# A change to a kernel

A Trainium2 kernel in Tile. Each change is traced through the code before it is run; then its result is given, and at the end why.

## The inputs

From the reference program:

~~~python
D_MODEL = 1024
BATCH = 1
SEQ = 256
DEPTH = 2
N_MIXERS = 2
RET_HEADS = 4
RET_QK_DIM = D_MODEL // RET_HEADS
RET_V_DIM = 2 * RET_QK_DIM
RET_CHUNK = 128
RET_IN_DIM = 2 * RET_HEADS * RET_QK_DIM + 2 * RET_HEADS * RET_V_DIM
NSA_HEADS = 16
NSA_GROUPS = 4
NSA_HPG = NSA_HEADS // NSA_GROUPS
NSA_HEAD_DIM = D_MODEL // NSA_HEADS
NSA_KV_DIM = NSA_GROUPS * NSA_HEAD_DIM
NSA_IN_DIM = D_MODEL + 6 * NSA_KV_DIM + 3 * NSA_HEADS
CMP_BLOCK = 32
CMP_STRIDE = 16
CMP_HIDDEN = 256
SEL_BLOCK = 64
SEL_TOP = 16
WINDOW = 512
Q_BLOCK = 128
FORCED_SCORE = 1e4
INVALID_SCORE = -1.0
D_FF = 2816
FFN_RES = 0.5
DN_ALPHA = (2 * DEPTH) ** 0.25
DN_BETA = (8 * DEPTH) ** -0.25
LN_EPS = 1e-5
GN_EPS = 1e-6
NEG_INF = -1e30
ADA_GAIN = 0.1
N_RET_LAYERS = (DEPTH + 1) // 2
N_NSA_LAYERS = DEPTH // 2
kernel_name = 'hybrid_retention_nsa_macaron_deepnorm'
_drawn_inputs = setup_inputs
def setup_inputs(seed: int = 0) -> dict:
    key = jax.random.key(seed)
    ks = jax.random.split(key, 20)
    def w(k, shape, fan_in, gain=1.0):
        return jax.random.normal(k, shape, jnp.float32) * (gain * fan_in ** -0.5)
    D = D_MODEL
    dh = NSA_HEAD_DIM
    return {
        'x': jax.random.normal(ks[0], (BATCH, SEQ, D), jnp.float32),
        'c': jax.random.normal(ks[1], (BATCH, D), jnp.float32),
        'ada_w': w(ks[2], (DEPTH, D, 9 * D), D, ADA_GAIN),
        'ada_b': 0.01 * jax.random.normal(ks[3], (DEPTH, 9 * D), jnp.float32),
        'ln_g': 1.0 + 0.02 * jax.random.normal(ks[4], (DEPTH, 3, D), jnp.float32),
        'ln_b': 0.02 * jax.random.normal(ks[5], (DEPTH, 3, D), jnp.float32),
        'ffn_w_in': w(ks[6], (DEPTH, 2, D, 2 * D_FF), D),
        'ffn_w_out': w(ks[7], (DEPTH, 2, D_FF, D), D_FF, DN_BETA),
        'ret_w_in': w(ks[8], (N_RET_LAYERS, D, RET_IN_DIM), D),
        'ret_w_out': w(ks[9], (N_RET_LAYERS, RET_HEADS * RET_V_DIM, D), RET_HEADS * RET_V_DIM, DN_BETA),
        'nsa_w_in': w(ks[10], (N_NSA_LAYERS, D, NSA_IN_DIM), D),
        'nsa_w_out': w(ks[11], (N_NSA_LAYERS, D, D), D, DN_BETA),
        'nsa_pe_k': 0.1 * jax.random.normal(ks[12], (N_NSA_LAYERS, CMP_BLOCK, dh), jnp.float32),
        'nsa_pe_v': 0.1 * jax.random.normal(ks[13], (N_NSA_LAYERS, CMP_BLOCK, dh), jnp.float32),
        'nsa_ck_w1': w(ks[14], (N_NSA_LAYERS, CMP_BLOCK * dh, CMP_HIDDEN), CMP_BLOCK * dh),
        'nsa_ck_w2': w(ks[15], (N_NSA_LAYERS, CMP_HIDDEN, dh), CMP_HIDDEN),
        'nsa_cv_w1': w(ks[16], (N_NSA_LAYERS, CMP_BLOCK * dh, CMP_HIDDEN), CMP_BLOCK * dh),
        'nsa_cv_w2': w(ks[17], (N_NSA_LAYERS, CMP_HIDDEN, dh), CMP_HIDDEN),
    }
def setup_inputs(seed=0):
    import zlib
    import numpy as np
    out = dict(_drawn_inputs(seed))
    spreads = {}
    factors = {'ada_b': 6.242, 'nsa_pe_k': 8.0, 'nsa_pe_v': 5.138, 'nsa_ck_w1': 3.168, 'nsa_ck_w2': 3.226}
    for name, (base, spread) in spreads.items():
        noise = np.random.default_rng([zlib.crc32(name.encode()), seed]).standard_normal(out[name].shape)
        drawn = base * np.exp(spread * noise) if base else spread * noise
        out[name] = jnp.asarray(drawn.astype(out[name].dtype))
    for name, factor in factors.items():
        out[name] = (out[name] * factor).astype(out[name].dtype)
    return out
~~~

## The kernel

This version passes the check below. Parts that the changes do not touch are left out, as marked.

~~~python
from contextlib import ExitStack
import numpy as np
import concourse.bass as bass
import concourse.tile as tile
from concourse import mybir
from concourse._compat import with_exitstack
F32 = mybir.dt.float32
F32R = mybir.dt.float32r
AF = mybir.ActivationFunctionType
ALU = mybir.AluOpType
AX = mybir.AxisListType
PSUM = bass.MemoryType.PSUM
DRAM = bass.MemoryType.DRAM
P = 128
D = 1024
KT = D // P
SEQ = 256
DFF = 2816
NF = DFF // P
CH = 2048
RH, RQK, RV = 4, 256, 512
NH, NG, DH = 16, 4, 64
HPG = NH // NG
NCMP, CMPB = 15, 32
HID = 256
NEG = -1e30
FAR = 1e33
ALPHA = float((2 * 2) ** 0.25)
# ... lines 29 to 32 left out
AHEAD = 2
FAR_AHEAD = 3
VCOLS = 1536
def stream_plan():
    plan = []
    def ffn(l, f):
        first = l == 0 and f == 0
        done = 0
        for i in range(NF):
            if not (first and i < NHEAD):
                plan.append(("in", l, f, i))
            elif i < KT:
                plan.append(("in0", l, f, i))
            while done < NF // 2 - TAIL and 2 * done + 3 <= i and not (first and i < NHEAD):
                plan.append(("out", l, f, done))
                done += 1
        plan.extend(("out", l, f, j) for j in range(done, NF // 2))
    ffn(0, 0)
    plan += [("rv", 0, 0), ("rv", 0, 1), ("rg", 0, 0), ("rg", 0, 1), ("rq", 0), ("rk", 0), ("rq", 1), ("rk", 1)]
    for h in range(1, RH):
        if h > 1:
            plan += [("rq", h), ("rk", h)]
        plan += [("rv", h, 0), ("rv", h, 1), ("rg", h, 0), ("rg", h, 1), ("ro", 2 * h - 2), ("ro", 2 * h - 1)]
# ... lines 56 to 63 stand in the diff
PLAN = stream_plan()
WHERE = {c: n for n, c in enumerate(PLAN)}
@with_exitstack
def tile_model(ctx, tc, io):
    nc = tc.nc
    V, A, G, T = nc.vector, nc.scalar, nc.gpsimd, nc.tensor
    const = ctx.enter_context(tc.tile_pool(name="const", bufs=1))
    wpool = ctx.enter_context(tc.tile_pool(name="wpool", bufs=2))
    work = ctx.enter_context(tc.tile_pool(name="work", bufs=2))
    psm = ctx.enter_context(tc.tile_pool(name="psm", bufs=4, space=PSUM))
    psy = ctx.enter_context(tc.tile_pool(name="psy", bufs=4, space=PSUM))
    dram = ctx.enter_context(tc.tile_pool(name="dram", bufs=1, space=DRAM))
    def bank(name, pool=None):
        pool = pool or psm
        return pool.tile([P, 512], F32, name=name, tag="y" if pool is psy else "m")
    def t4(name, shape=(P, D), dtype=F32):
        return work.tile(list(shape), dtype, name=name, tag="t4", bufs=7)
    def row_of(src, offset, name):
        r = t4(name)
        nc.sync.dma_start(r, bass.AP(tensor=src.tensor, offset=src.offset + offset, ap=[[0, P], [1, D]]))
        return r
    adab = const.tile([P, 2, 72], F32, name="adab")
    A.dma_start(adab, io["ada_b"])
    mhalf = const.tile([P, 1], F32, name="mhalf")
    G.memset(mhalf, -0.5)
    warm = const.tile([P, 1], F32, name="warm")
    A.activation(warm, mhalf, AF.Silu)
    cb = const.tile([P, D], F32, name="cb")
    nc.sync.dma_start(cb, bass.AP(tensor=io["c"].tensor, offset=io["c"].offset, ap=[[0, P], [1, D]]))
    A.activation(cb, cb, AF.Silu)
# ... lines 94 to 97 left out
    x_dram = [dram.tile([P, 2, D], F32, name=f"x_dram{s}") for s in range(5)]
    r_dram = [dram.tile([3 * KT, P], F32, name=f"r_dram{s}") for s in range(6)]
    def rstd_of(var, eps, name):
        r = work.tile([P, 1], F32, name=name, tag="rstd", bufs=4)
        G.tensor_scalar(r, var, eps, 1.0, op0=ALU.add, op1=ALU.mult)
        G.tensor_tensor(r, r, mhalf, op=ALU.pow)
# ... lines 104 to 110 left out
    ada_at, ada_tiles = [0], []
    def ada_fetch():
        l, m, k = ada_order[ada_at[0]]
        ada_at[0] += 1
        w = wpool.tile([P, D], F32, name="ada_w", tag="ada", bufs=3)
        nc.sync.dma_start(w, io["ada_w"][l, m, k])
        ada_tiles.append((l, m, k, w))
    def ada_run():
        l, m, k, w = ada_tiles.pop(0)
        u = m * KT + k
        V.scalar_tensor_tensor(w, w, 1.0, cb, op0=ALU.mult, op1=ALU.mult, accum_out=mod[:, l, u:u + 1])
# ... lines 122 to 127 left out
    ada_plan = [0, 0, 0, 0]
    def tick(at):
        n0, u0, n1, u1 = ada_plan
        while ada_tiles:
            ada_run()
        if n0 <= at < n1:
            upto = u0 - (u0 - u1) * (at - n0 + 1) // (n1 - n0)
            while ada_at[0] < min(upto, len(ada_order)):
# ... lines 136 to 143 left out
    def to_rows(s, first, n):
        def run():
            ps = bank(f"psr{s}_{first}")
            T.transpose(ps[:n * KT, :P], cols[:, s, first:first + n].rearrange("p a b -> p (a b)"), ident)
            r = work.tile([2 * KT, P], F32, name="rows", tag="rows", bufs=2)
            A.activation(r[:n * KT], ps[:n * KT, :P], AF.Copy)
            later.append([1, lambda: nc.sync.dma_start(r_dram[s][first * KT:(first + n) * KT], r[:n * KT])])
# ... lines 151 to 174 left out
        G.tensor_scalar(g, g, 1.0, rw, op0=ALU.add, op1=ALU.mult)
# ... lines 176 to 184 left out
    def prefetch(upto, vcols=VCOLS):
        while split[0] <= min(upto, len(PLAN) - 1):
            n = split[0]
            fetch(n)
            raw = raws.pop(n)
            hi = wpool.tile([P, CH], F32R, name="wh", tag="wh", bufs=5)
            lo = wpool.tile([P, CH], F32R, name="wl", tag="wl", bufs=5)
            for a in range(0, CH, CH if n else CH // 2):
                cs = slice(a, a + (CH if n else CH // 2))
                A.activation(hi[:, cs], raw[:, cs], AF.Copy)
            for e, a, b in ((V, 0, vcols), (G, vcols, CH)):
                e.tensor_tensor(lo[:, a:b], raw[:, a:b], hi[:, a:b].bitcast(F32), op=ALU.subtract)
            chunks[n] = (hi, lo)
            split[0] += 1
    def get(key, n=SEQ, ahead=AHEAD, vcols=VCOLS, far=FAR_AHEAD):
        at = WHERE[key]
        prefetch(at + ahead, vcols)
        tick(at)
        if far:
            fetch(split[0] - 1 + far)
        return [x.rearrange("p (k n) -> p k n", n=n) for x in chunks.pop(at)]
# ... lines 206 to 219 left out
    def out_side(y, t, half, w, j, f, first, last):
        (hi, lo), (fh, fl) = w, f
        cs = slice(half * 512, half * 512 + 512)
# ... lines 223 to 227 left out
        G.tensor_scalar(hi, x, 1.0, 0.0, op0=ALU.mult, op1=ALU.add)
        G.tensor_tensor(lo, x, hi.bitcast(F32), op=ALU.subtract)
    def split_psum(hi, lo, ps):
        A.activation(hi, ps, AF.Copy)
        return V.tensor_tensor(lo, ps, hi.bitcast(F32), op=ALU.subtract)
    class Parts:
        def __init__(self, total):
            self.tiles, self.total = {}, total
        def pair(self, j):
            if j not in self.tiles:
                self.tiles[j] = (work.tile([P, 2, SEQ], F32R, name="fh", tag="fh", bufs=5),
                                 work.tile([P, 2, SEQ], F32R, name="fl", tag="fl", bufs=5))
            return self.tiles[j]
        def at(self, i):
            h, l = self.pair(i // 2)
            return h[:, i % 2], l[:, i % 2]
    def banks_y(s):
        return [[bank(f"y{s}_{t}_{h}", psy) for h in range(2)] for t in range(2)]
    def outs(ys, parts, w, i):
        for t in range(2):
            for j in range(2):
                for h in range(2):
                    out_side(ys[t], t, h, w, j, parts.at(i + j), i + j == 0, False)
    def tail(ys, parts, ws, t, mid=None):
# ... lines 252 to 262 left out
    class Norm:
# ... lines 264 to 277 left out
        def half(self, t, h, y):
# ... lines 279 to 282 left out
            cs = slice(h * 512, h * 512 + 512)
# ... lines 284 to 286 left out
        def end(self, t):
# ... lines 288 to 292 left out
            for h in range(2):
                cs = slice(h * 512, h * 512 + 512)
# ... lines 295 to 297 left out
        def turn(self, t, hT, pool=None):
            for q in range(2):
                ps = bank(f"pst{self.s}_{t}_{q}", pool)
                for j in range(4):
                    k = 4 * q + j
                    T.transpose(ps[:, j * P:(j + 1) * P], self.u[t][:, k * P:(k + 1) * P], ident)
                hh, hl = [x[:, 4 * q:4 * q + 4, t * P:(t + 1) * P] for x in hT]
                last = split_psum(hh, hl, ps.rearrange("p (a b) -> p a b", a=4))
            return last
        def post(self, now):
            self.ln = self.ln_rows()
            def run(t):
                x, mv, r = self.x[t], self.mv[t], self.r[t]
                nm = work.tile([P, 1], F32, name="nm", tag="nm", bufs=2)
                G.tensor_scalar(nm, mv[:, 0:1], r, -1.0, op0=ALU.mult, op1=ALU.mult)
                G.tensor_scalar(x, x, r, nm, op0=ALU.mult, op1=ALU.add)
                G.tensor_tensor(x, x, self.ln[0], op=ALU.mult)
                G.tensor_tensor(x, x, self.ln[1], op=ALU.add)
                store = lambda: nc.sync.dma_start(x_dram[self.s][:, t, :], x)
                if now:
                    store()
                else:
                    later.append([2, store])
# ... lines 321 to 325 left out
    class Ffn:
# ... lines 327 to 331 left out
        def enter(self, ctx, hT):
            self.hT = hT
            self.pool = ctx.enter_context(tc.tile_pool(name=f"ffn{self.s}", bufs=2, reuse_waits="tile"))
# ... lines 335 to 342 left out
        def head(self, t, mid=None):
# ... lines 344 to 356 left out
            def turn():
                pt = bank(f"pat{self.s}_{t}")
                for i, sa in enumerate(sas):
                    T.transpose(pt[:, i * P:(i + 1) * P], sa, ident)
                ptv = pt.rearrange("p (a b) -> p a b", b=P)
                for i in range(0, HEAD, 2):
                    n = min(2, HEAD - i)
                    split_psum(*[x[:, :n, t * P:(t + 1) * P] for x in self.parts.pair(i // 2)], ptv[:, i:i + n])
# ... lines 365 to 384 left out
        def tail(self, t, mid=None):
# ... lines 386 to 388 left out
    def start(ffn):
        hh, hl = ffn.hT
        pss = [bank(f"p0_{i}", psm if i < 4 else psy) for i in range(NHEAD)]
        for k in range(KT):
# ... lines 393 to 403 left out
            for a, hs in ((hi, (hh, hl)), (lo, (hh,))):
                for i in range(NHEAD):
                    for u in range(2):
                        ps = pss[i][:, u * SEQ:(u + 1) * SEQ]
                        cs = slice(i * SEQ + u * P, i * SEQ + u * P + P)
# ... lines 409 to 415 left out
    class Retention:
# ... lines 417 to 419 left out
        def enter(self, ctx, hT):
            self.hT = hT
            self.pool = ctx.enter_context(tc.tile_pool(name="ret", bufs=1, reuse_waits="tile"))
# ... lines 423 to 425 left out
        def head(self, t, mid=None):
# ... lines 427 to 464 left out
        def scores(self, h, q, k):
            (qh, ql), (kh, kl) = q, k
            ps = bank(f"ps{h}")
            for j in range(2):
                o = ps[:, 0:SEQ] if j == 0 else ps[:, SEQ:SEQ + P]
                js, qs = slice(j * P, (j + 1) * P), slice(j * P, SEQ)
                for d in range(2):
                    T.matmul(o, kh[:, d, js], qh[:, d, qs], start=d == 0, stop=False)
                    T.matmul(o, kh[:, d, js], ql[:, d, qs], start=False, stop=False)
                    T.matmul(o, kl[:, d, js], qh[:, d, qs], start=False, stop=d == 1)
            s32 = self.pool.tile([P, 384], F32, name="s32", tag="s32")
            sh = self.pool.tile([P, 384], F32R, name="sh", tag="sh")
            sl = self.pool.tile([P, 384], F32R, name="sl", tag="sl")
            V.tensor_tensor(s32[:, :SEQ], ps[:, :SEQ], self.dec[:, h], op=ALU.mult)
            V.tensor_tensor(s32[:, SEQ:], ps[:, SEQ:384], self.dec[:, h, :P], op=ALU.mult)
            A.activation(sh, s32, AF.Copy)
            V.tensor_tensor(sl, s32, sh.bitcast(F32), op=ALU.subtract)
            return sh, sl
        def heads_out(self, h, s, v, sg):
            (vh, vl), turns = v, []
            for t in range(2):
                po = bank(f"po{h}_{t}")
# ... lines 487 to 499 left out
                def turn(t=t, on=on):
                    pt = bank(f"pto{h}_{t}")
                    for j in range(4):
                        T.transpose(pt[:, j * P:(j + 1) * P], on[:, j * P:(j + 1) * P], ident)
                    ptv = pt.rearrange("p (c a b) -> p c a b", c=2, a=2)
                    for c in range(2):
                        fh, fl = [x[:, :, t * P:(t + 1) * P] for x in self.parts.pair(2 * h + c)]
                        split_psum(fh, fl, ptv[:, c])
                turns.append(turn)
            return turns
        def body(self, first, ada):
            nc.sync.dma_start(self.dec, io["decay"])
            ada_plan[:] = [WHERE[("rg", 0, 1)], ada_at[0], WHERE[("rk", 3)], ada]
            w = get(("rg", 0, 1), 512)
            for t in range(2):
                self.rows("rg", 0, 1, self.pg, t, w)
            v = self.values(0, self.pv)
            sg = self.silu(0, self.pg)
            q, k = self.cols("rq", 0), self.cols("rk", 0)
            q1 = self.cols("rq", 1)
            s = self.scores(0, q, k)
            k1 = self.cols("rk", 1)
            turns = self.heads_out(0, s, v, sg)
            q, k = q1, k1
            for h in range(1, RH):
# ... lines 525 to 529 left out
                s = self.scores(h, q, k)
                sg = self.silu(h, self.full("rg", h))
                turns = self.heads_out(h, s, v, sg)
                if h == RH - 1:
                    self.norm = Norm(self.s)
                    self.norm.load_ab()
                if h == 1:
                    self.ys = banks_y(self.s)
                for c in (2 * h - 2, 2 * h - 1):
                    if c < 8 - TAIL:
                        outs(self.ys, self.parts, get(("ro", c), D), 2 * c)
            for f in turns:
                f()
        def tail(self, t, mid=None):
            if t == 0:
                self.wt = [get(("ro", j), D, 0) for j in range(8 - TAIL, 8)]
            tail(self.ys, self.parts, self.wt, t, mid)
    class Sparse:
        def __init__(self, s):
            self.s = s
            self.parts = Parts(8)
        def enter(self, ctx, hT):
            self.hT = hT
            pool = self.pool = ctx.enter_context(tc.tile_pool(name="nsa", bufs=1, reuse_waits="tile"))
            self.c = {}
            for name, shape in (("dist", [P, 2, P]), ("slope", [P, NH]), ("cbias", [P, 2, NH, 16]),
                                ("cmask", [P, 2, 16]), ("pe", [P, 2, 16]), ("w2", [P, 2, 2, DH])):
# ... lines 557 to 559 left out
            gw = t4("gw", (P, KT, 48))
            nc.sync.dma_start(gw, io["gate_w"])
            A.activation(gh, gw, AF.Copy)
            G.tensor_tensor(gl, gw, gh.bitcast(F32), op=ALU.subtract)
        def head(self, t, mid=None):
            if t == 0:
                self.w = [get(("nv", 0), 512, 0), get(("nv", 1), 512, 0), get(("nkc",), ahead=0)]
                self.vals = self.pool.tile([P, 2, 512], F32, name="vals")
                self.kc = self.pool.tile([P, 2, SEQ], F32, name="kc", tag="pT", bufs=3)
            p = bank(f"pnv{t}")
            for c in range(2):
                a_side(p, self.w[c], range(4 * c, 4 * c + 4), t, self.hT)
            A.activation(self.vals[:, t], p, AF.Copy)
            if mid is not None:
                mid()
            p = bank(f"pnkc{t}")
            a_side(p[:, :SEQ], self.w[2], range(KT), t, self.hT)
            A.activation(self.kc[:, t], p[:, :SEQ], AF.Copy)
        def pair(self, key, off=0):
            w = get(key)
            p = bank("p" + "".join(map(str, key)))
            for m in range(2):
                b_side(p[:, m * SEQ:(m + 1) * SEQ], w, m * P, P, self.hT)
            return p
        def gates(self):
            p = bank("pgate")
            b_side(p[:48, :SEQ], self.gw, 0, 48, self.hT)
            ge = self.pool.tile([48, SEQ], F32, name="ge", tag="ge")
            A.activation(ge, p[:48, :SEQ], AF.Exp, scale=-1.0)
            def turn():
                p = bank("pgt")
                for t in range(2):
                    T.transpose(p[:, t * 48:(t + 1) * 48], ge[:, t * P:(t + 1) * P], ident[:48, :48])
                self.gt = self.pool.tile([P, 2, 48], F32, name="gt")
                V.tensor_scalar(self.gt, p[:, :96].rearrange("p (a b) -> p a b", a=2), 1.0, None, op0=ALU.add)
                V.reciprocal(self.gt, self.gt)
# ... lines 596 to 602 stand in the diff
                    i = pv[gp * 64:gp * 64 + 64, :, par:SEQ]
                    if par:
# ... lines 605 to 611 stand in the diff
                src = bass.AP(tensor=src.tensor, offset=src.offset, ap=[list(src.ap[0]), [2, 16], [16, NCMP]])
                V.tensor_tensor(bt[:, :, g * NCMP:(g + 1) * NCMP], src,
                                self.c["pe"][:, n, :, None].to_broadcast([P, 16, NCMP]), op=ALU.add)
            A.activation(bh, bt, AF.Copy)
            V.tensor_tensor(bl, bt, bh.bitcast(F32), op=ALU.subtract)
            return bh, bl
        def hidden(self, n, wk, b):
            bh, bl = b
            ph = bank(f"ph{n}")
            o = ph[:60, :HID]
            for c in range(2):
                wh, wl = get((wk, c), HID)
                for k in range(8):
                    kk = 8 * c + k
# ... lines 626 to 646 stand in the diff
            p = bank("pkcmp")
            for m in range(2):
                T.matmul(p[:64, :60], self.c["w2"][:, 0, m], ht[:, m], start=m == 0, stop=m == 1)
            pv = p[:64, :60].rearrange("p (g n) -> p g n", g=NG)
            self.kc12 = kc = [self.pool.tile([P, NG, 16], F32R, name=f"kc{x}") for x in (1, 2)]
            for x in kc:
                G.tensor_scalar(x, ident[:, :NG * 16].rearrange("p (g n) -> p g n", g=NG), 0.0, 0.0, op0=ALU.mult, op1=ALU.add)
            for hf in range(2):
                split_psum(*[x[hf * 64:hf * 64 + 64, :, :NCMP] for x in kc], pv)
        def vals_cmp(self, ht):
            p = bank("pvcmp")
            for g in range(NG):
                for m in range(2):
                    T.matmul(p[:NCMP, g * DH:(g + 1) * DH], ht[:, m, g * NCMP:(g + 1) * NCMP],
                             self.c["w2"][:, 1, m], start=m == 0, stop=m == 1)
            self.vc = self.pool.tile([NCMP, NG, DH], F32, name="vc")
            V.tensor_copy(self.vc, p[:NCMP, :NG * DH].rearrange("p (g n) -> p g n", g=NG))
        def keys(self, p):
            k12 = [self.pool.tile([P, 2, 2, SEQ], F32R, name=f"k{x}", tag=f"k{x}") for x in (1, 2)]
            for br in range(2):
                src = p[br * 64:br * 64 + 64].rearrange("p (g n) -> p g n", g=2)
                split_psum(*[x[0:64, :, br] for x in k12], src)
            for x, e in zip(k12, (A, G)):
                i, o = x[0:64].rearrange("p g b n -> p (g b n)"), x[64:128].rearrange("p g b n -> p (g b n)")
                if e is A:
                    A.activation(o, i.bitcast(F32), AF.Copy)
                else:
                    G.tensor_scalar(o, i.bitcast(F32), 1.0, 0.0, op0=ALU.mult, op1=ALU.add)
# ... lines 675 to 681 stand in the diff
                A.activation(qs[0:64, par::2], src, AF.Copy, scale=DH ** -0.5)
                V.scalar_tensor_tensor(qs[64:128, par::2], src, DH ** -0.5, qs[0:64, par::2].bitcast(F32),
                                       op0=ALU.mult, op1=ALU.subtract)
            return qs
        def group(self, g, qs, k):
            w = lambda name, shape, bufs=2: self.pool.tile(shape, F32, name=name, tag=name, bufs=bufs)
            return dict(g=g, qs=qs, k=k, e=[None, None, None],
                        sums=w("sums", [P, 2, 2, 2, 2]), nmax=w("nmax", [P, 2, 2, 2, 2]),
                        ec=w("ec", [P, 2, HPG, 16]), cm=w("cm", [P, 2, HPG]), cs=w("cs", [P, 2, HPG]))
        def scores(self, a, pr):
            g, e = a["g"], a["e"]
            k1, k2 = [x[:, g % 2] for x in a["k"]]
            dist = self.c["dist"]
            if pr == 0:
                e[0] = t4(f"e{g}_0", (P, HPG, 2, P))
            e[1 + pr] = t4(f"e{g}_{1 + pr}", (P, 2, 2, SEQ))
            for hd in (2 * pr, 2 * pr + 1):
                sl = self.c["slope"][:, g * HPG + hd:g * HPG + hd + 1]
                q = [a["qs"][:, hd, t * P:(t + 1) * P] for t in range(2)]
# ... lines 701 to 709 stand in the diff
                                       x[:, :SEQ].rearrange("p (b n) -> p b n", b=2), op0=ALU.mult, op1=ALU.add)
# ... lines 711 to 759 stand in the diff
                    if todo[n] is None:
                        T.transpose(o[:16], ec[:, t, hd], ident)
                    elif t == 0:
                        T.transpose(o, e[0][:, hd, todo[n][0]], ident)
                    else:
                        br, j = todo[n]
                        T.transpose(o, e[1 + hd // 2][:, hd % 2, br, j * P:(j + 1) * P], ident)
                pT = self.pool.tile([P, 512], F32, name="pT", tag="pT", bufs=3)
                if todo[n] is None:
                    A.activation(pT[:16], pt[:16], AF.Copy)
                    ready.append((self.vc[:, g], pT[:NCMP]))
                else:
# ... lines 772 to 840 stand in the diff
                self.wt = [get(("no", j), D, 0) for j in range(4 - TAIL, 4)]
# ... lines 842 to 848 stand in the diff
    stages[0].enter(inner, h)
    start(stages[0])
    for s, part in enumerate(stages):
        part.body(NHEAD if s == 0 else HEAD, ada_by[s])
        norm = part.norm
        if s == 5:
            for t in range(2):
                part.tail(t, lambda: norm.half(t, 0, part.ys[t]))
                norm.half(t, 1, part.ys[t])
                norm.end(t)
# ... lines 859 to 872 stand in the diff
        inner = ExitStack()
        nxt.enter(inner, h)
        prefetch(at + 3)
        nxt.head(0, lambda: norm.turn(1, h, psy))
        prefetch(at + 4)
        nxt.head(1)
        norm.post(s == 3)
    inner.close()
def blocks(w):
    return w.reshape(-1, P, w.shape[1]).transpose(1, 0, 2)
def chunk(inp, key):
    kind = key[0]
    cat = np.concatenate
    if kind in ("in", "in0", "out"):
        _, l, f, i = key
        if kind == "out":
            return blocks(inp["ffn_w_out"][l, f][2 * i * P:(2 * i + 2) * P])
        w = inp["ffn_w_in"][l, f]
        if kind == "in":
            return blocks(cat([w[:, i * P:(i + 1) * P], w[:, DFF + i * P:DFF + (i + 1) * P]], 1))
        r = w[i * P:(i + 1) * P]
        n = NHEAD * P
        return np.stack([r[:, :n].reshape(P, NHEAD, P), r[:, DFF:DFF + n].reshape(P, NHEAD, P)], 2)
# ... lines 896 to 905 left out
    if kind in ("ck", "cv"):
        return blocks(inp[f"nsa_{kind}_w1"][0][key[1] * 1024:(key[1] + 1) * 1024])
    if kind == "no":
        return blocks(inp["nsa_w_out"][0][2 * key[1] * P:(2 * key[1] + 2) * P])
    w = inp["nsa_w_in"][0]
    kv = [w[:, D + 256 * j:D + 256 * (j + 1)] for j in range(6)]
    if kind == "nkc":
        return blocks(kv[0])
    if kind == "nvc":
        return blocks(kv[1])
    if kind == "nv":
        return blocks(cat([kv[3], kv[5]], 1)[key[1] * 512:(key[1] + 1) * 512])
    if kind == "nq":
# ... lines 919 to 921 left out
def constants():
    f = np.float32
    i = np.arange(P)
    lg = np.log(f(1.0) - np.exp2(f(-5.0) - np.arange(RH, dtype=f)))
    d = np.arange(SEQ)[None, :] - i[:, None]
    decay = np.where(d[:, None, :] >= 0, np.exp(lg[None, :, None] * np.maximum(d, 0)[:, None, :].astype(f)), 0.0)
    decay = (decay * RQK ** -0.5).astype(f)
    far = (P + i[:, None] - i[None, :]).astype(f)
    near = np.where(i[:, None] >= i[None, :], i[:, None] - i[None, :], FAR).astype(f)
    slopes = np.exp2(f(-8.0) * np.arange(1, NH + 1, dtype=f) / f(NH)).astype(f)
    end = np.arange(16) * 16 + CMPB - 1
    t = i[:, None] + P * np.arange(2)[None, :]
    dc = t[:, :, None] - end
    ok = (dc >= 0) & (np.arange(16) < NCMP)
    cbias = np.where(ok[:, :, None, :], -slopes[:, None] * dc[:, :, None, :].astype(f), f(NEG)).astype(f)
    return {
        "ident": np.eye(P, dtype=f),
        "decay": np.ascontiguousarray(decay),
        "dist": np.ascontiguousarray(np.stack([far, near], 1)),
        "slope": np.ascontiguousarray(np.broadcast_to(-slopes, (P, NH))),
        "cbias": np.ascontiguousarray(cbias),
        "cmask": np.ascontiguousarray(ok.astype(f)),
    }
def layout(inp):
    c = np.ascontiguousarray
    x = inp["x"][0]
    out = {
        "x": c(x.reshape(2, P, D).transpose(1, 0, 2)),
        "xT": c(x.T.reshape(KT, P, SEQ).transpose(1, 0, 2)),
        "c": c(inp["c"][0]),
        "ada_w": c(inp["ada_w"].transpose(0, 2, 1).reshape(2, 9, KT, P, D)),
        "ada_b": c(inp["ada_b"].reshape(2, 72, P).transpose(2, 0, 1)),
        "ln_cols": c(np.stack([inp["ln_g"], inp["ln_b"]]).reshape(2, 6, KT, P).transpose(3, 0, 1, 2)),
        "ln_rows": c(np.stack([inp["ln_g"], inp["ln_b"]]).reshape(2, 6, D)),
        "gate_w": c(blocks(inp["nsa_w_in"][0][:, D + 6 * 256:])),
        "pe": c(np.stack([inp["nsa_pe_k"][0], inp["nsa_pe_v"][0]]).reshape(2, 16, P).transpose(2, 0, 1)),
        "w2": c(np.stack([inp["nsa_ck_w2"][0], inp["nsa_cv_w2"][0]]).reshape(2, 2, P, DH).transpose(2, 0, 1, 3)),
    }
    w = np.empty((len(PLAN), P, CH), np.float32)
    for n, key in enumerate(PLAN):
        w[n] = chunk(inp, key).reshape(P, CH)
    out["w"] = w
    out.update(constants())
    return out
def kernel(**inputs):
    import concourse.bacc as bacc
    from concourse.bass_utils import run_bass_kernel_spmd
    arrays = layout({k: np.asarray(v) for k, v in inputs.items()})
    nc = bacc.Bacc("TRN2", target_bir_lowering=False, num_devices=1, dynamic_dma_scratch_size=1024)
    io = {k: nc.dram_tensor(f"in_{k}", a.shape, mybir.dt.from_np(a.dtype), kind="ExternalInput").ap()
# ... lines 972 to 978 stand in the diff
~~~

## The check

Each version is built for the chip and then run in the instruction-level simulator with its race detector on. The run must end, and the outputs must be finite and agree with the reference within bounds. A version can fail by a data race, a semaphore race, a deadlock, NaN or inf, wrong values, a read of memory that it has not written, or a refusal by the build. The simulator fills memory that was never written with NaN and refuses most reads of bytes that still belong to an earlier tile. Tile gives a tile its slot at its first write; tiles of one tag take their slots in the order in which the code first writes them, while other ready work may be reordered; a deadlock over slots is found when the kernel is built.

## Change 1, to the kernel above

~~~diff
--- before.py
+++ after.py
@@ -56,8 +56,8 @@
     plan += [("ro", 6), ("ro", 7)]
     ffn(0, 1)
     ffn(1, 0)
-    plan += [("nv", 0), ("nv", 1), ("nkc",), ("nvc",), ("nk", 0), ("ck", 0), ("ck", 1), ("nq", 0)]
-    plan += [("cv", 0), ("cv", 1), ("nq", 1), ("nk", 1), ("nq", 2), ("nq", 3)]
+    plan += [("nv", 0), ("nv", 1), ("nkc",), ("nvc",), ("nk", 0), ("nq", 0), ("nq", 1)]
+    plan += [("ck", 0), ("ck", 1), ("cv", 0), ("cv", 1), ("nk", 1), ("nq", 2), ("nq", 3)]
     plan += [("no", j) for j in range(4)]
     ffn(1, 1)
     return plan
@@ -596,7 +596,7 @@
             return turn
         def windows(self, n, p):
             pv = p.rearrange("p (m n) -> p m n", m=2)
-            tt = t4(f"tt{n}", (P, NG, SEQ))
+            tt = wpool.tile([P, NG, SEQ], F32, name=f"tt{n}", tag="ada", bufs=3)
             for gp in range(2):
                 for par in range(2):
                     o = tt[par * 64:par * 64 + 64, gp::2, 0:SEQ - par]
@@ -605,7 +605,7 @@
                         A.activation(o, i, AF.Copy)
                     else:
                         V.tensor_copy(o, i)
-            bt = t4(f"bt{n}", (P, 16, NG * NCMP))
+            bt = wpool.tile([P, 16, NG * NCMP], F32, name=f"bt{n}", tag="ada", bufs=3)
             bh, bl = [t4(f"b{n}{x}", (P, 16, NG * NCMP), F32R) for x in range(2)]
             for g in range(NG):
                 src = tt[:, g, :]
@@ -626,21 +626,23 @@
                     T.matmul(o, bh[:, kk], wh[:, k], start=kk == 0, stop=False)
                     T.matmul(o, bh[:, kk], wl[:, k], start=False, stop=False)
                     T.matmul(o, bl[:, kk], wh[:, k], start=False, stop=kk == 15)
-            hx = self.pool.tile([60, HID], F32, name="hx", tag="hx")
-            hu = self.pool.tile([60, HID], F32, name="hu", tag="hu")
+            hx = self.pool.tile([60, HID], F32, name="hx", tag="hx", bufs=2)
+            c0 = float(np.sqrt(2.0 / np.pi))
             V.tensor_copy(hx, o)
+            hu = self.pool.tile([60, HID], F32, name="hu", tag="hu", bufs=2)
             G.tensor_tensor(hu, hx, hx, op=ALU.mult)
-            c0 = float(np.sqrt(2.0 / np.pi))
             G.tensor_scalar(hu, hu, 0.044715 * c0, c0, op0=ALU.mult, op1=ALU.add)
             G.tensor_tensor(hu, hu, hx, op=ALU.mult)
-            A.activation(hu, hu, AF.Tanh)
-            V.scalar_tensor_tensor(hx, hu, 1.0, hx, op0=ALU.add, op1=ALU.mult)
+            A.activation(hu, hu, AF.Exp, scale=-2.0)
+            V.tensor_scalar(hu, hu, 1.0, None, op0=ALU.add)
+            V.reciprocal(hu, hu)
+            V.tensor_tensor(hx, hu, hx, op=ALU.mult)
             def turn():
                 p = bank(f"pht{n}")
                 for m in range(2):
                     T.transpose(p[:, m * 60:(m + 1) * 60], hx[:, m * P:(m + 1) * P], ident[:60, :60])
                 ht = self.pool.tile([P, 2, 60], F32, name="ht", tag=f"ht{n}")
-                A.activation(ht, p[:, :120].rearrange("p (a b) -> p a b", a=2), AF.Copy, scale=0.5)
+                A.activation(ht, p[:, :120].rearrange("p (a b) -> p a b", a=2), AF.Copy)
                 return ht
             return turn
         def keys_cmp(self, ht):
@@ -675,7 +677,7 @@
             return k12
         def queries(self, g):
             p = self.pair(("nq", g))
-            qs = t4(f"qs{g}", (P, HPG, SEQ), F32R)
+            qs = wpool.tile([P, HPG, SEQ], F32R, name=f"qs{g}", tag="ada", bufs=3)
             qv = p.rearrange("p (m n) -> p m n", m=2)
             for par in range(2):
                 src = qv[par * 64:par * 64 + 64]
@@ -701,9 +703,6 @@
                 x, y = bank(f"px{g}_{hd}", psy), bank(f"py{g}_{hd}", psy)
                 for n, kk in enumerate((k1, k2)):
                     T.matmul(x[:, :SEQ], q[0], kk[:, :, :P], start=n == 0, stop=n == 1)
-                for t in range(2):
-                    for n in range(2):
-                        T.matmul(x[:, SEQ + 16 * t:SEQ + 16 * t + 16], q[t], self.kc12[n][:, g], start=n == 0, stop=n == 1)
                 for n, kk in enumerate((k1, k2)):
                     T.matmul(y, q[1], kk.rearrange("p b n -> p (b n)"), start=n == 0, stop=n == 1)
                 V.scalar_tensor_tensor(e[0][:, hd], dist[:, 1:2, :].to_broadcast([P, 2, P]), sl,
@@ -711,49 +710,57 @@
                 V.scalar_tensor_tensor(e[1 + pr][:, hd % 2], dist.rearrange("p j n -> p (j n)")[:, None, :]
                                        .to_broadcast([P, 2, SEQ]), sl,
                                        y.rearrange("p (b n) -> p b n", b=2), op0=ALU.mult, op1=ALU.add)
-                V.tensor_tensor(a["ec"][:, :, hd], x[:, SEQ:SEQ + 32].rearrange("p (t n) -> p t n", t=2),
-                                self.c["cbias"][:, :, g * HPG + hd], op=ALU.add)
             hs = slice(2 * pr, 2 * pr + 2)
             V.tensor_reduce(a["nmax"][:, pr, 0], e[0][:, hs], axis=AX.X, op=ALU.max, negate=True)
             V.tensor_reduce(a["nmax"][:, pr, 1], e[1 + pr], axis=AX.X, op=ALU.max, negate=True)
-            if pr == 1:
-                ec, cm = a["ec"], a["cm"]
-                V.tensor_reduce(cm, ec, axis=AX.X, op=ALU.max)
-                ev = ec.rearrange("p a b c -> p (a b) c")
-                G.tensor_tensor(ev, ev, cm.rearrange("p a b -> p (a b)")[:, :, None].to_broadcast([P, 8, 16]),
-                                op=ALU.subtract)
+        def scores_cmp(self, a):
+            g, ec, cm = a["g"], a["ec"], a["cm"]
+            x = bank(f"pxc{g}")
+            for hd in range(HPG):
+                for t in range(2):
+                    o = x[:, (t * HPG + hd) * 16:(t * HPG + hd + 1) * 16]
+                    for n in range(2):
+                        T.matmul(o, a["qs"][:, hd, t * P:(t + 1) * P], self.kc12[n][:, g], start=n == 0, stop=n == 1)
+            V.tensor_tensor(ec, x[:, :P].rearrange("p (t h n) -> p t h n", t=2, h=HPG),
+                            self.c["cbias"][:, :, g * HPG:(g + 1) * HPG], op=ALU.add)
+            V.tensor_reduce(cm, ec, axis=AX.X, op=ALU.max)
+            ev = ec.rearrange("p a b c -> p (a b) c")
+            G.tensor_tensor(ev, ev, cm.rearrange("p a b -> p (a b)")[:, :, None].to_broadcast([P, 8, 16]),
+                            op=ALU.subtract)
+        def gates_of(self, g):
+            return self.gt[:, :, g * 12:(g + 1) * 12].rearrange("p t (h b) -> p t h b", b=3)
+        def exps_cmp(self, a):
+            g, ec, cs = a["g"], a["ec"], a["cs"]
+            A.activation(ec, ec, AF.Exp)
+            V.tensor_reduce(cs, ec, axis=AX.X, op=ALU.add)
+            V.reciprocal(cs, cs)
+            G.tensor_tensor(cs, cs, self.gates_of(g)[:, :, :, 0], op=ALU.mult)
+            for t in range(2):
+                G.tensor_tensor(ec[:, t], ec[:, t], self.c["cmask"][:, t, None, :].to_broadcast([P, HPG, 16]),
+                                op=ALU.mult)
+                G.tensor_tensor(ec[:, t], ec[:, t], cs[:, t, :, None].to_broadcast([P, HPG, 16]), op=ALU.mult)
         def exps(self, a, pr):
-            g, e, nmax, sums, ec, cs = (a[x] for x in ("g", "e", "nmax", "sums", "ec", "cs"))
-            views = [[e[0][:, 2 * pr + h] if t == 0 else e[1 + pr][:, h] for h in range(2)] for t in range(2)]
-            for t in range(2):
-                for h in range(2):
-                    for br in range(2):
-                        x = views[t][h][:, br]
-                        A.activation(x, x, AF.Exp, bias=nmax[:, pr, t, h, br:br + 1],
-                                     accum_out=sums[:, pr, t, h, br:br + 1])
-            gv = self.gt[:, :, g * 12:(g + 1) * 12].rearrange("p t (h b) -> p t h b", b=3)
-            V.reciprocal(sums[:, pr], sums[:, pr])
-            G.tensor_tensor(sums[:, pr], sums[:, pr], gv[:, :, 2 * pr:2 * pr + 2, 1:], op=ALU.mult)
-            for t in range(2):
-                for h in range(2):
-                    for br in range(2):
-                        x = views[t][h][:, br]
-                        G.tensor_scalar(x, x, sums[:, pr, t, h, br:br + 1], 0.0, op0=ALU.mult, op1=ALU.add)
-            if pr == 1:
-                A.activation(ec, ec, AF.Exp)
-                V.tensor_reduce(cs, ec, axis=AX.X, op=ALU.add)
-                V.reciprocal(cs, cs)
-                G.tensor_tensor(cs, cs, gv[:, :, :, 0], op=ALU.mult)
-                for t in range(2):
-                    G.tensor_tensor(ec[:, t], ec[:, t], self.c["cmask"][:, t, None, :].to_broadcast([P, HPG, 16]),
-                                    op=ALU.mult)
-                    G.tensor_tensor(ec[:, t], ec[:, t], cs[:, t, :, None].to_broadcast([P, HPG, 16]), op=ALU.mult)
-        def mix(self, a, t, mid=None):
+            g, e, nmax, sums = (a[x] for x in ("g", "e", "nmax", "sums"))
+            every = [(t, h, br) for t in range(2) for h in range(2) for br in range(2)]
+            view = lambda t, h, br: (e[0][:, 2 * pr + h] if t == 0 else e[1 + pr][:, h])[:, br]
+            def one(t, h, br):
+                x = view(t, h, br)
+                A.activation(x, x, AF.Exp, bias=nmax[:, pr, t, h, br:br + 1], accum_out=sums[:, pr, t, h, br:br + 1])
+                if br == 1 and h == 1:
+                    s = sums[:, pr, t]
+                    V.reciprocal(s, s)
+                    G.tensor_tensor(s, s, self.gates_of(g)[:, t, 2 * pr:2 * pr + 2, 1:], op=ALU.mult)
+                    for i in every:
+                        if i[0] == t:
+                            x = view(*i)
+                            G.tensor_scalar(x, x, sums[:, pr, t, i[1], i[2]:i[2] + 1], 0.0, op0=ALU.mult, op1=ALU.add)
+            return [lambda i=i: one(*i) for i in every]
+        def mix(self, a, t):
             g, e, ec = a["g"], a["e"], a["ec"]
             todo = [(br, j) for j in range(t + 1) for br in range(2)] + [None]
-            po = bank(f"pno{g}_{t}")
             ready = []
-            def turn(n):
+            def turn():
+                n = len(ready)
                 pt = bank(f"ppt{g}_{t}_{n}")
                 for hd in range(HPG):
                     o = pt[:, hd * P:(hd + 1) * P]
@@ -772,69 +779,80 @@
                     br, j = todo[n]
                     A.activation(pT, pt, AF.Copy)
                     ready.append((self.vals[:, j, br * 256 + g * DH:br * 256 + (g + 1) * DH], pT))
-            turn(0)
-            turn(1)
-            if mid is not None:
-                mid()
-            for n in range(len(todo)):
-                T.matmul(po[:64, :], *ready[n], start=n == 0, stop=n == len(todo) - 1)
-                if n + 2 < len(todo):
-                    turn(n + 2)
-            fh, fl = self.parts.pair(g)
-            pov = po[:64].rearrange("p (h n) -> p h n", h=HPG)
-            for par in range(2):
-                o, l = [x[par * 64:par * 64 + 64, :, t * P:(t + 1) * P] for x in (fh, fl)]
-                split_psum(o, l, pov[:, par::2])
+            def begin():
+                turn()
+                turn()
+            def run(between, n_between=2, after=None):
+                po = bank(f"pno{g}_{t}")
+                for n in range(len(todo)):
+                    for _ in range(n_between):
+                        if between:
+                            between.pop(0)()
+                    T.matmul(po[:64, :], *ready[n], start=n == 0, stop=n == len(todo) - 1)
+                    if n + 2 < len(todo):
+                        turn()
+                    elif n + 2 == len(todo) and after is not None:
+                        after()
+                fh, fl = self.parts.pair(g)
+                pov = po[:64].rearrange("p (h n) -> p h n", h=HPG)
+                for par in range(2):
+                    o, l = [x[par * 64:par * 64 + 64, :, t * P:(t + 1) * P] for x in (fh, fl)]
+                    split_psum(o, l, pov[:, par::2])
+            return begin, run
         def body(self, first, ada):
-            ada_plan[:] = [WHERE[("nvc",)], ada_at[0], WHERE[("nq", 1)], ada]
+            ada_plan[:] = [0, 0, 0, 0]
+            pv = self.pair(("nvc",))
             p = bank("pkct")
             for m in range(2):
                 for t in range(2):
                     T.transpose(p[:, m * SEQ + t * P:][:, :P], self.kc[:, t, m * P:(m + 1) * P], ident)
             bk = self.windows(0, p)
-            pv = self.pair(("nvc",))
             bv = self.windows(1, pv)
             k = self.keys(self.pair(("nk", 0)))
-            hk = self.hidden(0, "ck", bk)
             q0 = self.queries(0)
             gt = self.gates()
-            hk = hk()
-            gt()
-            self.keys_cmp(hk)
             a = self.group(0, q0, k)
             self.scores(a, 0)
-            self.exps(a, 0)
+            gt()
             self.scores(a, 1)
-            self.exps(a, 1)
+            es = self.exps(a, 0) + self.exps(a, 1)
+            for f in es[:8]:
+                f()
+            q1 = self.queries(1)
+            hk = self.hidden(0, "ck", bk)
+            for f in es[8:]:
+                f()
             hv = self.hidden(1, "cv", bv)
-            q = self.queries(1)
-            hv = hv()
-            for g in (1, 2):
-                b = self.group(g, q, k)
-                def both(pr):
-                    self.scores(b, pr)
-                    if g == 1 and pr == 0:
-                        self.vals_cmp(hv)
-                self.mix(a, 0, lambda: both(0))
-                self.exps(b, 0)
-                self.mix(a, 1, lambda: both(1))
-                self.exps(b, 1)
+            self.keys_cmp(hk())
+            self.scores_cmp(a)
+            self.exps_cmp(a)
+            b = self.group(1, q1, k)
+            self.scores(b, 0)
+            self.vals_cmp(hv())
+            self.scores(b, 1)
+            self.scores_cmp(b)
+            for g in range(4):
+                m0, m1 = self.mix(a, 0), self.mix(a, 1)
+                m0[0]()
+                if g in (1, 2):
+                    b = self.group(g + 1, q, k)
+                    self.scores(b, 0)
+                    self.scores(b, 1)
+                    self.scores_cmp(b)
+                if g < 3:
+                    self.exps_cmp(b)
+                    es = self.exps(b, 0) + self.exps(b, 1)
+                m0[1](es, 2, m1[0])
+                m1[1](es)
                 a = b
-                if g == 1:
+                if g == 0:
                     k = self.keys(self.pair(("nk", 1)))
-                q = self.queries(g + 1)
-            b = self.group(3, q, k)
-            self.scores(b, 0)
-            self.exps(b, 0)
-            self.scores(b, 1)
-            self.exps(b, 1)
-            self.mix(a, 0)
-            self.mix(a, 1)
-            self.norm = Norm(self.s)
-            self.ys = banks_y(self.s)
-            outs(self.ys, self.parts, get(("no", 0), D), 0)
-            self.mix(b, 0)
-            self.mix(b, 1)
+                if g < 2:
+                    q = self.queries(g + 2)
+                if g == 2:
+                    self.norm = Norm(self.s)
+                    self.ys = banks_y(self.s)
+                    outs(self.ys, self.parts, get(("no", 0), D), 0)
             self.norm.load_ab()
         def tail(self, t, mid=None):
             if t == 0:
@@ -842,7 +860,7 @@
             tail(self.ys, self.parts, self.wt, t, mid)
     stages = [Ffn(0), Retention(1), Ffn(2), Ffn(3), Sparse(4), Ffn(5)]
     starts = [None, ("rv", 0, 0), ("in", 0, 1, 0), ("in", 1, 0, 0), ("nv", 0), ("in", 1, 1, 0)]
-    ada_by = [40, 64, 92, 122, 136, 144]
+    ada_by = [40, 70, 106, 144, 144, 144]
     new_h = lambda: tuple(work.tile([P, KT, SEQ], F32R, name=n, tag=n, bufs=1) for n in ("hh", "hl"))
     inner = ExitStack()
     h = new_h()
@@ -859,14 +877,15 @@
             break
         nxt = stages[s + 1]
         at = WHERE[starts[s + 1]]
-        prefetch(at + 1)
+        prefetch(at, 512)
         h = new_h()
         part.tail(0, lambda: norm.half(0, 0, part.ys[0]))
         norm.half(0, 1, part.ys[0])
         norm.end(0)
-        prefetch(at + 2, 512)
+        prefetch(at + 1, 512)
         part.tail(1, lambda: norm.turn(0, h))
         norm.half(1, 0, part.ys[1])
+        prefetch(at + 2, 512)
         norm.half(1, 1, part.ys[1])
         norm.end(1)
         inner.close()
@@ -972,7 +991,7 @@
           for k, a in arrays.items()}
     io["out"] = nc.dram_tensor("out_0", (SEQ, D), F32, kind="ExternalOutput").ap()
     with tile.TileContext(nc) as tc:
-        if True:
+        with tc.manual_schedule(engines=None):
             tile_model(tc, io)
     r = run_bass_kernel_spmd(nc, [{f"in_{k}": a for k, a in arrays.items()}], core_ids=[0])
     return np.asarray(r.results[0]["out_0"]).reshape(1, SEQ, D)
~~~

### Trace

1. The hunks in order.
- Plan: the `nq` 0 and 1 chunks move ahead of `ck`/`cv`, and `nk` 1 follows `cv` 1.
- `windows`: `tt` and `bt` move from tag `t4` to `wpool` tag `ada` (3 slots of 4 KiB).
- `hidden`: `hx`/`hu` get 2 slots; Tanh becomes Exp, add, reciprocal, multiply; `ht` loses its 0.5.
- `queries`: `qs` moves to tag `ada`.
- `scores`: the compressed scores leave bank `x` for the new `scores_cmp`, bank `pxc` in `psm`.
- `exps` returns a list of 8 closures; `exps_cmp` is separate.
- `mix` returns `begin, run`.
- `body` is reordered and its ada plan is emptied.
- `ada_by` is raised; two of the stage-transition chunks are prefetched later.
- The build enters `tc.manual_schedule(engines=None)`.

2. Chunk order. `prefetch` splits the chunks in plan order into 5 `wh`/`wl` slots, so the gets should follow the plan. Code order: head takes nv0, nv1, nkc; body takes nvc, nk0, nq0, nq1 (`q1 = self.queries(1)`), ck0, ck1, cv0, cv1, then in g=0 nk1 and nq2, in g=1 nq3, in g=2 no0. That equals the new plan lines. `layout` builds `w` from `PLAN`, so data follow. Transition prefetches reach at+2, then at+3 and at+4: the same five chunks as before, with at+1 and at+2 later.

3. Tag `ada`. Does a fourth tile wait on one still needed? Write order is tt0, bt0, tt1, bt1, qs0, qs1, qs2, qs3. bt1 needs tt0's slot, already read into bt0. qs0 needs bt0, already read for `bh`, `bl`. qs1 takes tt1's slot, qs2 bt1's, and qs3 qs0's, whose last read is `scores_cmp(a)` before the loop. Earlier `ada_w` tiles are consumed by `while ada_tiles: ada_run()`, at the latest at the first get of the stage. Sizes: bt is 16·60 = 960 words and qs is 4·256 = 1024, so 4 KiB holds both. No cycle.

4. Modulation. 144 = 2·9·8 is the whole ada order; it is now requested by stage 3 (`ada_by` 144). With the plan at zero, `n0 <= at < n1` is false, so nothing more is fetched. Stage 5 receives u0 = u1 = 144. Deadlines only move earlier.

5. Tag `t4`, 7 slots. Four `b` tiles and e0_0, e0_1, e0_2 make seven. e1's three come after both `hidden` calls, when four `b` tiles are free. e2 comes in g=1 with e0 dead and e1 live; e3 likewise. `Norm` at g=2 sees only e3 live, as it did before. Its own t4 count stands in left-out lines.

6. `hx` lifetimes. `hk()` runs after `hidden(1)` has written a second `hx`; with one slot the write of the second would wait for the PE transpose of the first, but `bufs=2` gives each its own. This adds 2 KiB; the total cannot be formed.

7. `exps`, `mix`. For t=0 `todo` has 3 entries, for t=1 it has 5. `m0[0]` makes two pT; n=0 multiplies ready 0 then turns the third; n=1 multiplies ready 1, then `after` makes m1's two, using the slots of ready 0 and 1, both already multiplied. m1's third pT needs ready 2 of m0, multiplied at n=2. Pops: 2·3 + 2·5 = 16 = 8 + 8 closures, so all of b's exps end inside g. For g=3 `es` is empty from g=2. In `one`, h=1, br=1 is the last of each t, so sums are whole before the reciprocal. Order holds.

8. Banks. `pxc` holds 8 slices of 16 columns; each pair start/stop closes before the next start, and the Trainium skill's PSUM page says the clear removes bits, not data, so finished slices survive. (t·4+h)·16 matches the "t h n" view. `kc12` is written by `keys_cmp(hk())` before `scores_cmp(a)`. `gt()` precedes the first exps. `psy` is given to `ys` at g=2 after group 3's scores. `k1`/`k2` are rewritten by nk1 after groups 0 and 1 are scored. Nothing open here.

9. The new activation. Algebra: 0.5·x·(1+tanh u) = x/(1+exp(−2u)), so dropping 0.5 is right. The range is a separate question: `A.activation(hu, hu, AF.Exp, scale=-2.0)` overflows fp32 once −2u > 88.7, that is u < −44.4. With u = 0.798x + 0.0357x³, x = −10.1 gives −8.1 − 36.8 = −44.9. So x below about −10.1 makes inf.

10. How large is x for n=0? Keys are normalized, lightly modulated rows times a unit-gain weight, spread about 1. `nsa_pe_k` is 0.1·8.0 = 0.8. `nsa_ck_w1` has unit fan-in gain times 3.168. Spread of x: 3.168·sqrt(1 + 0.64) ≈ 4.06. −10.1 is 2.5 spreads, about 0.6 % of 60·256 = 15360 elements, so some 90 overflow. Deeper, x = −16 gives u ≈ −159 and exp(318). For n=1 the spread is about sqrt(1 + 0.26) ≈ 1.1, which is harmless.

11. What follows the inf. `V.tensor_scalar(hu, hu, 1.0, ...)` keeps inf, `V.reciprocal` gives 0, and 0 times a finite x is −0, the correct gelu limit. So the final output could stay finite and right, yet `hu` holds inf in SBUF on the way. The removed Tanh saturated at −1 and had no such value; the masks elsewhere use finite −1e30 and 1e33. An inf met on the way counts as a failure in the list given.

12. Remaining places: `manual_schedule` has no definition in the printed lines; the traced program order shows no slot cycle.

13. Weighing: ordering, slots and shapes close. The one certain departure is the overflow of Exp in `hidden(0, ...)`, reached on any schedule with these inputs. The doubt is whether a transient inf that becomes 0 is rejected. Forecast: the run is expected to stop on inf at the Exp of `hu`; otherwise it would likely pass.

Verdict before the run: it produces NaN or inf (chance of passing: 31 in 100).

### Result

The version produced NaN or inf.

~~~text
NonfiniteError: dt.float32@hu_8419_set:[[256, 60], [1, 256]]_acted has 76 nonfinite elements, 0.49479166666666663%
~~~

## Trying a fix

Steps 9 to 11 found this. `hu_8419` is the [60, 256] tile `hu` of `hidden`; 76 of 15360 elements is the printed 0.4948 %, matching step 10's estimate for `A.activation(hu, hu, AF.Exp, scale=-2.0)`. The repair must bound `hu` from below before that Exp.

~~~diff
--- before.py
+++ after.py
@@ -634,4 +634,5 @@
             G.tensor_scalar(hu, hu, 0.044715 * c0, c0, op0=ALU.mult, op1=ALU.add)
             G.tensor_tensor(hu, hu, hx, op=ALU.mult)
+            V.tensor_scalar(hu, hu, -40.0, None, op0=ALU.max)
             A.activation(hu, hu, AF.Exp, scale=-2.0)
             V.tensor_scalar(hu, hu, 1.0, None, op0=ALU.add)
~~~

With `hu` at least -40 the Exp is at most exp(80), about 5.5e34, and its reciprocal is about 1.8e-35. Both are finite, and the product with `hx` is practically the zero that gelu has there. Positive `hu` only drives the Exp towards 0. No tile is added, just two in-place instructions over the two `hidden` calls. The remaining risk is a fault hidden behind the stop, in the reordered body or under `manual_schedule`; the trace found none, so a pass is likely. Chance of passing: 84 in 100.

The patched version passed the check.

The run confirms that the bound at -40 removes the nonfinite values and that nothing behind them fails in the simulator; the patched version was not run on a chip. The patch cures the fault and keeps the whole change, at the price of one more Vector instruction in each `hidden` call. `gates` has the same unbounded form, `A.activation(ge, p[:48, :SEQ], AF.Exp, scale=-1.0)`; it passes with these inputs, but would overflow for a gate input below about -88.7.

## Why change 1 failed

The deciding rule, that a nonfinite result of an activation (`_acted`) is refused even where the final output would be right, comes from the message. Before the change `AF.Tanh`, which saturates at −1, protected these elements.

On a chip (not run) the code's arithmetic carries inf to 1/inf = 0 and the product to −0, gelu's own limit, so only the checker seems to object. The Trainium skill, on its page "ScalarE: Activation LUTs", gives +Inf as exp's result for an input of +Inf.

The trace in hindsight. The forecast was right. Steps 9 and 10 decided it: the threshold x ≈ −10.1 recounts (−8.06 − 36.76 = −44.8), and the spread 3.168·sqrt(1.64) = 4.06 holds. Step 11's algebra, inf to 0 to −0, also holds; step 13's open doubt, whether a transient inf is rejected, is settled: it is. Step 4 rested on left-out lines for when the ada plan runs, step 5 on the left-out t4 counts of `Norm`, and step 12 left `manual_schedule` unexplained. The patched version keeps those orders and slots, so in the simulator they raised no failure.

To carry over. When a saturating function such as Tanh is rewritten through Exp, compute the largest exponent from the input scales and look for a clamp before the Exp, even where a later reciprocal would turn inf into the right 0.
